# A change to a kernel

A Trainium2 kernel in raw Bass. Each change is traced through the code before it is run; then its result is given, and at the end why.

## The inputs

From the reference program:

~~~python
D_MODEL = 1024
BATCH = 1
SEQ = 512
DEPTH = 1
GRID_W = 64
CTX_LEN = 256
N_HEADS = 16
Q_RANK = 256
KV_RANK = 128
NOPE_DIM = 64
ROPE_DIM = 32
V_DIM = 64
ROPE_THETA = 10000.0
Q_BLOCK = 128
ATTN_SCALE = (NOPE_DIM + ROPE_DIM) ** -0.5
CONV_CH = D_MODEL
CONV_WIDTH = 31
CONV_HALF = CONV_WIDTH // 2
P_HEADS = 8
N_KEYS = 128
N_EXPERTS = N_KEYS * N_KEYS
P_DK = 256
P_TOPK = 16
P_CHUNK = 128
EPS = 1e-6
OFF_Q = 0
OFF_KV = Q_RANK
OFF_CONV = Q_RANK + KV_RANK + ROPE_DIM
OFF_GATE = OFF_CONV + 2 * CONV_CH
N_IN = OFF_GATE + 2 * D_MODEL
DEPTH_2 = 2
N_MIXERS = 2
N_A = (DEPTH_2 + 1) // 2
N_B = DEPTH_2 // 2
A_HEADS = 16
A_QK_DIM = 64
A_V_DIM = 64
A_KV_RANK = 256
IDX_HEADS = 8
IDX_DIM = 64
TOPK_MAX = 256
A_SPLITS = [A_HEADS * A_QK_DIM,
            A_HEADS * A_QK_DIM + A_KV_RANK,
            A_HEADS * A_QK_DIM + A_KV_RANK + IDX_HEADS * IDX_DIM,
            A_HEADS * A_QK_DIM + A_KV_RANK + IDX_HEADS * IDX_DIM + IDX_DIM]
A_IN = A_SPLITS[-1] + IDX_HEADS
def setup_inputs(seed=0):
    out = dict(first_inputs(seed))
    for name, value in second_inputs(seed + 1).items():
        if name != "x":
            out[name + "_2"] = value
    return out
def setup_inputs(seed=0):
    import zlib
    import numpy as np
    out = dict(_drawn_inputs(seed))
    spreads = {}
    factors = {'ctx': 3.555,
     'norm1_g': 5.769,
     'q_norm_g': 8.0,
     'kv_norm_g': 8.0,
     'conv_b': 6.969,
     'conv_ln_g': 5.741,
     'conv_ln_b': 8.0,
     'ada_b_2': 3.517,
     'a_kv_norm_2': 8.0,
     'b_subln_2': 8.0}
    for name, (base, spread) in spreads.items():
        noise = np.random.default_rng([zlib.crc32(name.encode()), seed]).standard_normal(out[name].shape)
        drawn = base * np.exp(spread * noise) if base else spread * noise
        out[name] = __import__('jax').numpy.asarray(drawn.astype(out[name].dtype))
    for name, factor in factors.items():
        out[name] = (out[name] * factor).astype(out[name].dtype)
    return out
~~~

## The kernel

This version passes the check below. Parts that the changes do not touch are left out, as marked.

~~~python
from contextlib import ExitStack
import numpy as np
import concourse.bass as bass
from concourse import mybir
F32 = mybir.dt.float32
F32R = mybir.dt.float32r
U32 = mybir.dt.uint32
ACT = mybir.ActivationFunctionType
ALU = mybir.AluOpType
AX = mybir.AxisListType
P = 128
D = 1024
KC = D // P
T = 512
TC = 256
TB = T // P
# ... lines 17 to 32 left out
SEL = 128
# ... lines 34 to 36 left out
LOWEST = -3.0e38
TAKEN = -1.0e38
# ... lines 39 to 45 left out
RING = 4
# ... lines 47 to 60 left out
R_DSA_IN = R_F + 45
R_DSA = R_DSA_IN + 2
R_AWO = R_DSA + 4
# ... lines 64 to 98 left out
UP_AT = {n: i for i, (kind, n) in enumerate(ORDER) if kind == "up"}
DOWN_AT = {n: i for i, (kind, n) in enumerate(ORDER) if kind == "down"}
# ... lines 101 to 120 left out
def build(nc, w_all, w_mods, w_modr, c_rows, x_t, ctx_t, pack, trig, trig_q, sub_keys, rel_bias, bias_hot, b_lambda, w_uv, out):
# ... lines 122 to 127 left out
    with ExitStack() as ctx:
# ... lines 129 to 131 left out
        def at(kb, name, shape, dt=F32):
            return nc.alloc_sbuf_tensor_at(name, shape, dt, offset=base + int(kb * 1024))
# ... lines 134 to 138 left out
        mod_up = [at(kb, f"mod_up{q}", [P, 2, MOD_UP * P]) for q, kb in enumerate((72, 88, 125.5 + 17, 125.5 + 63))]
# ... lines 140 to 148 left out
        ident = at(122.5, "ident", [P, P])
# ... lines 150 to 154 left out
        eps = at(124.375, "eps", [P, 2])
        nmax = at(124.4375, "nmax", [P, 4])
        psum_row = at(124.5, "psum_row", [P, 16])
        rrow = at(124.5625, "rrow", [P, 16])
        lam = at(124.625, "lam", [P, 8])
        shift = at(124.8125, "shift", [P, 8])
        iota = at(125, "iota", [P, P])
        S = 125.5
        ypad = at(S, "ypad", [P, KC, T + 2 * HALF_W])
        KT = [[at(S + kb + 3 * m, f"KT{x}_{m}", [P, KEYS]) for m in range(2)] for x, kb in enumerate((17, 70))]
# ... lines 165 to 175 left out
        QT = [[at(kb + 2 * m, f"QT{x}_{m}", [P, T]) for m in range(2)] for x, kb in enumerate((S + 39, 107))]
        VT = at(S + 43, "VT", [P, KEYS])
        Vk = [at(kb, f"Vk{x}", [P, 6, P]) for x, kb in enumerate((S + 46, 104))]
# ... lines 179 to 182 left out
        Pm = [at(S + kb, f"Pm{j}", [P, KEYS]) for j, kb in enumerate((49, 52, 67))]
# ... lines 184 to 202 left out
        half_i = [at(S + kb, f"half_i{m}", [P, TB, TOPK], U32) for m, kb in enumerate((28, 28.25, 29.5, 29.75))]
# ... lines 204 to 222 left out
        UV = [at(kb, f"UV{j}", [P, 2 * D]) for j, kb in enumerate((112, 48, S + 50, S + 58, S + 70, 104))]
# ... lines 224 to 226 left out
        crow1 = at(S + 8, "crow1", [P, D])
        pair_i = at(S + 66, "pair_i", [P, NS], U32)
        pair_g = at(S + 66.5, "pair_g", [P, NS])
        pair_s = at(S + 67, "pair_s", [P, NS])
        pair_w = at(S + 67.5, "pair_w", [P, NS])
        pair_a = psum_row
        KVH = at(S, "KVH", [P, 2, T], F32R)
        KVL = at(S + 4, "KVL", [P, 2, T], F32R)
        M = [None] + [at(S + 8 + 2 * b, f"M{b + 1}", [P, T], F32R) for b in range(3)]
        ident_r = at(104, "ident_r", [P, P], F32R)
        kvT = at(S + 14, "kvT", [P, 2, T])
        iqT = at(S + 18, "iqT", [P, 4, T])
        ikT = at(S + 26, "ikT", [P, T])
        iwT = at(S + 28, "iwT", [P, T])
        IW = at(S + 30, "IW", [P, TB, IDX_H])
        top8 = at(S + 30.25, "top8", [P, 4, 8])
        score = [None] + [at(S + 31 + 2 * b, f"score{b + 1}", [P, T]) for b in range(3)]
        hotz = at(S + 38, "hotz", [BUCKETS + 1, BIAS_Z])
        relb = at(S + 40.5, "relb", [BUCKETS + 1, HEADS])
        lb_sb = at(S + 34, "lb_sb", [P, 256])
        brow = at(S + 41, "brow", [HEADS, BIAS_Z])
        Tb = [at(S + 14 + 2 * j, f"Tb{j}", [P, T]) for j in range(4)]
        Qa = at(S + 46, "Qa", [P, PAIRS, T])
        Ka = at(S + 62, "Ka", [P, PAIRS, T])
        Va = [at(kb, f"Va{p}", [P, TB, P]) for p, kb in
              enumerate((S + 22, S + 24, S + 28, 106, 112, 114, 116, 118))]
        q2 = [at(kb, f"q2_{j}", [P, T]) for j, kb in enumerate((S + 22, 106))]
        k2 = [at(kb, f"k2_{j}", [P, T]) for j, kb in enumerate((S + 24, 114))]
        vT2 = at(S + 26, "vT2", [P, T])
        v2 = [at(kb, f"v2_{j}", [P, TB, P]) for j, kb in enumerate((S + 28, 118))]
        ss = [at(S + 30 + 2 * j, f"ss{j}", [P, T]) for j in range(2)]
        P2 = [at(S + kb, f"P2_{j}", [P, T]) for j, kb in enumerate((34, 36, 78, 80))]
        E2 = P2 + ss
        PT2 = [at(kb, f"PT2_{j}", [P, TB, T]) for j, kb in enumerate((S + 38, 48))]
        OH = at(S + 46, "OH", [P, KC, T], F32R)
        OL = at(S + 62, "OL", [P, KC, T], F32R)
        HH = at(S, "HH", [P, 16, T], F32R)
        HL = at(S + 32, "HL", [P, 16, T], F32R)
        Y2 = at(S + 64, "Y2", [P, KC, T])
        ps = ctx.enter_context(nc.psum_tensor("ps", [P, 8, T], F32))
        psf = ps[:].rearrange("p b t -> p (b t)")
        def bank(b, n=T):
            return psf[:, b * T:b * T + n]
        def col(name, k=0, n=1):
            c = _cols[name] + k
            return pk[:, c:c + n]
        consts_in = sem("consts_in")
        x_in, ctx_in = sem("x_in"), sem("ctx_in")
        landed = [sem(f"landed{j}") for j in range(RING)]
        hi_done, lo_done, unit_done = sem("hi_done"), sem("lo_done"), sem("unit_done")
        mod_landed = [sem(f"mod_landed{j}") for j in range(2)]
        up_in = [sem(f"up_in{q}") for q in range(4)]
        mod_rows, mod_copied, mod_ready = sem("mod_rows"), sem("mod_copied"), sem("mod_ready")
        modx_used = sem("modx_used")
        trig_in, ckv_made = sem("trig_in"), sem("ckv_made")
        crow_in, crow_done = sem("crow_in"), sem("crow_done")
        consts_made, cvec_done, cvec_zero = sem("consts_made"), sem("cvec_done"), sem("cvec_zero")
        met = {n: sem(f"met_{n}") for n in ("pe", "act", "dve")}
        sq_done, sq_used, sums_done, root_done, rinv_done = (
            sem("sq_done"), sem("sq_used"), sem("sums_done"), sem("root_done"), sem("rinv_done"))
        norm_t, norm_f, norm_lo = sem("norm_t"), sem("norm_f"), sem("norm_lo")
        centred = sem("centred")
        x_made = sem("x_made")
        in_evac_a, in_evac_d = sem("in_evac_a"), sem("in_evac_d")
# ... lines 291 to 318 left out
        ix_scored, ix_masked, masks_made = sem("ix_scored"), sem("ix_masked"), sem("masks_made")
# ... lines 320 to 323 left out
        shared = ("q_ev", "k_ev", "v_ev", "vt", "vr", "s", "mx", "ex", "pd", "tp", "te", "pv", "oh", "ol")
        att = [{n: sem(f"{n}_{a}") for n in shared + own}
# ... lines 326 to 351 left out
        def lo_ahead(dve, r, j):
            split_lo(dve, *ahead(r, j))
        def product(slot, weight_tiles, out_ap, rhs_pairs, start=True, stop=True):
            last = None
            n = len(weight_tiles)
            for x, (k, (rh, rl)) in enumerate(zip(weight_tiles, rhs_pairs)):
# ... lines 358 to 367 left out
        def pe_abreast(pe, r, banks, pairs, ready):
            pe.wait_ge(lo_done, RING * r + len(banks))
            for k in range(8):
                ready(k)
                for j, b in enumerate(banks):
# ... lines 373 to 409 left out
        def dve_total(dve, tl, total, w):
            for k in range(1, KC):
                dve.wait_ge(sq_done, tl["sq"] + k + 1)
                nc.vector.tensor_tensor(total[:, 0:w], sq[0][:, 0:w] if k == 1 else total[:, 0:w],
                                        sq[k % 2][:, 0:w], ALU.add).then_inc(sq_used, 1)
# ... lines 415 to 421 left out
        def act_root(act, tl, n, w, e, b=4):
# ... lines 423 to 425 left out
            nc.scalar.activation(root[:, 0:w], bank(b, w), ACT.Sqrt, bias=eps[:, e:e + 1],
# ... lines 427 to 497 left out
        def unfold4(b, src, used=None):
            for q in range(4):
                ins = nc.tensor.matmul(bank(b)[:, q * P:(q + 1) * P],
                                       ident[:, 32 * q:32 * q + 1].to_broadcast([P, P]), src,
# ... lines 502 to 505 left out
        def pe_turning(b, n):
            for _ in range(n):
                nc.tensor.matmul(bank(b, P), ones[:], ident[:], start=True, stop=True)
# ... lines 509 to 578 left out
        def _(sp):
# ... lines 580 to 602 left out
            with sp.Fori(2, R_MLA + 1) as r:
# ... lines 604 to 626 left out
            with sp.Fori(R_PW + 5, R_DSA_IN + 1) as r:
# ... lines 628 to 644 left out
            with sp.Fori(R_DSA_IN + 4, R_MLP1 + 1) as r:
# ... lines 646 to 659 left out
            with sp.Fori(R_DIFF + 2, ROUNDS + 1) as r:
# ... lines 661 to 667 left out
        def _(pool):
# ... lines 669 to 671 left out
            g.memset(ident[:], 0.0)
            g.memset(eps[:, 0:1], EPS1)
            g.memset(eps[:, 1:2], EPS2)
# ... lines 675 to 678 left out
            g.affine_select(out=ident[:], in_=ident[:], compare_op=ALU.not_equal, fill=1.0, base=0,
                            pattern=[[-1, P]], channel_multiplier=1).then_inc(consts_made, 1)
            with pool.Fori(0, GI) as i:
# ... lines 682 to 718 left out
            for b in range(1, TB):
                pool.wait_ge(ix_scored, b)
                blk = score[b][:, b * P:(b + 1) * P]
                g.affine_select(out=blk, in_=blk, compare_op=ALU.is_ge, fill=LOWEST, base=0,
                                pattern=[[-1, P]], channel_multiplier=1).then_inc(ix_masked, 1)
            pool.wait_ge(bias_out, 16)
            for a in range(2):
                if a:
                    pool.wait_ge(unit_done, RING * R_DIFF)
                for p in range(PAIRS):
                    for m in range(2):
                        if p >= 2:
                            pool.wait_ge(att[a]["mx"], 8 * (p - 1))
# ... lines 732 to 735 left out
        def act_root_table(act):
            nc.scalar.activation(lam[:, 6:7], eps[:, 0:1], ACT.Sqrt)
# ... lines 738 to 751 left out
        def act_post(act, tl, layer, which, k0, final):
# ... lines 753 to 757 left out
            nc.scalar.activation(root[:, 0:P], rinv[:, 2 * P:3 * P], ACT.Sqrt, bias=eps[:, 1:2]).then_inc(root_done, 1)
# ... lines 759 to 768 left out
        def unit_at(a, p, x):
            u = (2, 3)[a] * p + x
            return (R_DSA, R_DIFF)[a] + u // RING, u % RING
# ... lines 772 to 774 left out
        def act_sources(act):
            sc, A = nc.scalar, att[0]
# ... lines 777 to 781 left out
            for p in range(PAIRS):
                hi_ahead(act, *unit_at(0, p, 0))
                act.wait_ge(unit_done, unit_count(0, p, 0))
                sc.activation(Qa[:, p, :], bank(4 + p % 2), ACT.Copy, scale=SCALE2).then_inc(A["q_ev"], 1)
                if p:
                    flipped(p - 1)
                hi_ahead(act, *unit_at(0, p, 1))
                act.wait_ge(A["k_mm"], p + 1)
                sc.activation(Ka[:, p, :], bank(6), ACT.Copy).then_inc(A["k_ev"], 1)
                act.wait_ge(unit_done, unit_count(0, p, 1))
                if p:
                    act.wait_ge(A["vt"], p)
                sc.activation(vT2[:], bank(7), ACT.Copy).then_inc(A["v_ev"], 1)
            flipped(PAIRS - 1)
        def act_selected(act):
            sc, A = nc.scalar, att[0]
            def exponential(u, m):
                w, x, c = (u % TB + 1) * P, 2 * u + m, (2 * u + m) % 4
                act.wait_ge(A["mx"], x + 1)
                sc.activation(E2[x % 6][:, 0:w], E2[x % 6][:, 0:w], ACT.Exp, bias=nmax[:, c:c + 1], scale=-1.0,
                              accum_out=psum_row[:, c:c + 1]).then_inc(A["ex"], 1)
            def turned(u, m):
                p, b = u // TB, u % TB
                act.wait_ge(A["tp"], 2 * u + m + 1)
                if b % 2 == 0 and p:
                    act.wait_ge(A["pv"], 2 * p - 1 + b // 2)
                sc.activation(PT2[m][:, 0:b + 1, b * P:(b + 1) * P],
                              bank(4 + m, (b + 1) * P).rearrange("p (c k) -> p c k", k=P),
                              ACT.Copy).then_inc(A["te"], 1)
# ... lines 811 to 816 stand in the diff
            for u in range(TB * PAIRS):
                for m in range(2):
                    turned(u, m)
                if u + 2 < TB * PAIRS:
                    for m in range(2):
                        exponential(u + 2, m)
                if u % TB == 2 and u > TB:
                    heads_out(u // TB - 1)
            heads_out(PAIRS - 1)
        def act_diff(act):
            sc, A = nc.scalar, att[1]
            def key_out(p):
                act.wait_ge(unit_done, unit_count(1, p, 0))
                sc.activation(k2[p % 2][:], bank(2), ACT.Copy).then_inc(A["k_ev"], 1)
            def query_out(p):
                act.wait_ge(unit_done, unit_count(1, p, 1))
                sc.activation(q2[p % 2][:], bank(3), ACT.Copy, scale=SCALE2).then_inc(A["q_ev"], 1)
            def value_out(p):
                act.wait_ge(unit_done, unit_count(1, p, 2))
                if p:
                    act.wait_ge(A["vt"], p)
                sc.activation(vT2[:], bank(7), ACT.Copy).then_inc(A["v_ev"], 1)
            def flipped(p):
                act.wait_ge(A["vt"], p + 1)
                if p >= 2:
                    act.wait_ge(A["pv"], p - 1)
                sc.activation(v2[p % 2][:].rearrange("p c k -> p (c k)"), bank(2), ACT.Copy).then_inc(A["vr"], 1)
            def exponentials(u):
                w, c = (u % TB + 1) * P, 2 * u % 4
                for m in range(2):
                    e = E2[(2 * u + m) % 6][:, 0:w]
                    act.wait_ge(A["mx"], 2 * u + m + 1)
                    sc.activation(e, e, ACT.Exp, bias=nmax[:, c + m:c + m + 1], scale=-1.0,
                                  accum_out=psum_row[:, c + m:c + m + 1]).then_inc(A["ex"], 1)
            def turned(u):
                p, b = u // TB, u % TB
                act.wait_ge(A["tp"], u + 1)
# ... lines 854 to 861 left out
            def root_out(p):
                act.wait_ge(A["oss"], p + 1)
                sc.activation(root[:], bank(7), ACT.Sqrt, bias=eps[:, 1:2],
                              scale=1.0 / P).then_inc(A["rt"], 1)
            def head_out(p):
# ... lines 867 to 869 left out
                sc.activation(OH[:, p, :], t_sb[0][:], ACT.Copy, scale=lam[:, 5:6])
                sc.activation(f_sb[0][:], t_sb[0][:], ACT.Copy, scale=lam[:, 5:6]).then_inc(A["ort"], 1)
# ... lines 872 to 933 left out
        def _(act):
# ... lines 935 to 966 left out
            for n, (lo, w) in enumerate(((0, T), (T, TC))):
# ... lines 968 to 990 left out
            with act.Fori(1, 4) as i:
# ... lines 992 to 996 left out
            with act.Fori(0, 4) as i:
# ... lines 998 to 1031 left out
            def exponential(t):
# ... lines 1033 to 1035 left out
                sc.activation(Pm[t % 3][:], bank(2 * (t % 2), KEYS), ACT.Exp, bias=nmax[:, t % 2:t % 2 + 1],
# ... lines 1037 to 1156 left out
            sc.activation(ev, ev, ACT.Exp).then_inc(z_ready, 1)
# ... lines 1158 to 1178 left out
            with act.Fori(0, GI) as i:
# ... lines 1180 to 1261 left out
            sc.activation(lam[:, 2:4], lam[:, 0:2], ACT.Exp).then_inc(lam_exp, 1)
# ... lines 1263 to 1270 left out
        def dve_retrieve(dve, tl):
            v = nc.vector
            def pick(g, r, k0, k1, breaks):
                m = g % 2
                def splits(b):
                    for k in range(k0 + b * (k1 - k0) // breaks, k0 + (b + 1) * (k1 - k0) // breaks):
                        lo_ahead(dve, r + k // RING, k % RING)
                dve.wait_ge(sc_evac, g + 1)
                v.memset(nmax[:, 0:1], 0.0)
# ... lines 1280 to 1284 left out
                for b in range(TB):
                    v.max_index(top_i[m][:, b, 0:8], top_v[m][:, b, 0:8], src[:, b, :])
                    v.match_replace(left[:, b, :], top_v[m][:, b, 0:8], src[:, b, :], LOWEST)
# ... lines 1288 to 1301 left out
                for lo, n, x0, x1, y in ((0, WIDE, 0, 4, TOPK), (WIDE, LONG, 4, TOPK, 4)):
                    v.tensor_tensor(cand[:, :, lo:lo + n].rearrange("p b (x y) -> p b x y", y=y),
                                    top_v[0][:, :, x0:x1].unsqueeze(3).to_broadcast([P, TB, x1 - x0, y]),
                                    top_v[1][:, :, 0:y].unsqueeze(2).to_broadcast([P, TB, x1 - x0, y]), ALU.add)
# ... lines 1306 to 1311 left out
                for b in range(TB):
                    v.max_index(best_i[:, b, 0:8], best[:, b, 0:8], cand[:, b, :])
                    v.match_replace(cand2[:, b, :], best[:, b, 0:8], cand[:, b, :], LOWEST)
# ... lines 1315 to 1330 left out
                v.scalar_tensor_tensor(half_f[0][:], half_i[2][:], -12.0, half_i[0][:], ALU.add, ALU.max)
                v.scalar_tensor_tensor(half_f[1][:], best_i[:], float(WIDE), half_i[3][:], ALU.is_lt, ALU.mult)
                dve.drain()
                v.tensor_tensor(half_f[1][:], half_f[1][:], half_i[1][:], ALU.add)
                for x in range(2):
# ... lines 1336 to 1347 left out
                    v.tensor_reduce(E[x][:, :, h, :], hit[:].rearrange("p b (x y) -> p b x y", x=TOPK),
                                    AX.X, ALU.add)
                    dve.drain()
                    splits(11 + 3 * x)
            for j in range(RING):
                lo_ahead(dve, R_PQ, j)
            for i in range(1, 4):
                for j, (k0, k1, breaks) in enumerate(((0, 1, 3), (1, 6, 15), (6, 7, 3), (7, 12, 15))):
                    pick(RING * i - RING + j, R_PQ + 3 * i - 2, k0, k1, breaks)
            for j, (k0, k1, breaks) in enumerate(((0, 1, 3), (1, 10, 15), (10, 11, 3), (11, 20, 15))):
# ... lines 1358 to 1364 left out
            v.tensor_reduce(zsum[:], bv, AX.X, ALU.add)
# ... lines 1366 to 1369 left out
            for c in range(2):
                lo_ahead(dve, R_UP + 5, c)
            dve.drain()
            of = lambda m: E[m][:, TB - 1].rearrange("p h k -> p (h k)")
            v.scalar_tensor_tensor(pair_s[:], of(0), float(NK), of(1), ALU.mult, ALU.add)
# ... lines 1375 to 1378 left out
        def dve_residual_norm(dve, tl, r0, layer, which):
            v = nc.vector
            g0 = 48 * layer + 16
            v.tensor_scalar(gain[:, :, 1], MOD2[:, g0:g0 + 8], 1.0, None, ALU.add)
            dve_modulated(dve, layer, which)
            for n in range(8):
                if n or layer == 0:
                    lo_ahead(dve, r0 + n // 4, n % 4)
# ... lines 1387 to 1389 left out
                v.scalar_tensor_tensor(X[:, n, :], bank(dense_banks[r0][n % 4]), gain[:, n, 1:2], X[:, n, :], ALU.mult,
                                       ALU.add).then_inc(x_made, 1)
# ... lines 1392 to 1408 left out
        def dve_modulated(dve, layer, which):
# ... lines 1410 to 1413 left out
            v.tensor_scalar(g, MOD2[:, s0 + 8:s0 + 16], 1.0, None, ALU.add)
# ... lines 1415 to 1418 left out
            v.tensor_tensor(shift[:], shift[:], MOD2[:, s0:s0 + 8], ALU.add)
# ... lines 1420 to 1431 left out
            v.scalar_tensor_tensor(rinv[:, 2 * P:3 * P], bank(4, P), 1.0 / D, rinv[:, P:2 * P], ALU.mult,
                                   ALU.subtract).then_inc(centred, 1)
            tl["root"] += 1
            dve.wait_ge(root_done, tl["root"])
            v.reciprocal(rinv[:, 3 * P:4 * P], root[:, 0:P]).then_inc(rinv_done, 1)
            dve.wait_ge(sums_done, tl["mean"] + 3)
            tl["mean"] += 3
            tl["cen"] += final + 3
            inverse = bank(7 if which == 0 else 6)
            for k in range(KC):
                v.tensor_tensor(xk(k), xk(k), bank(6 if which == 0 else 1), ALU.subtract).then_inc(centred, 1)
                if k == 0:
                    if (layer, which) == (0, 1):
                        dve_modulated(dve, layer, which)
                    dve.wait_ge(sums_done, tl["mean"] + 1)
                if k >= 2 and not last:
                    dve_low(dve, tl, rhk, rlk, k - 2, T)
                dve.wait_ge(centred, tl["cen"] + k + 1)
                dve_scale(dve, tl, xk, k, T, inverse)
            tl["cen"] += KC
            tl["mean"] += 1
            if not last:
                for k in range(KC - 2, KC):
                    dve_low(dve, tl, rhk, rlk, k, T)
        def dve_kept(dve, c, b, k):
            nc.vector.scalar_tensor_tensor(xk(k), xk(k), col("ln_g", c + k), bank(b), ALU.mult, ALU.mult)
            dve.drain()
            nc.vector.tensor_scalar(xk(k), xk(k), col("ln_b", c + k), ALPHA, ALU.add, ALU.mult)
        def bias_block(dve, a, p, m, b):
# ... lines 1461 to 1477 stand in the diff
                v.reciprocal(rrow[:, c:c + 2], psum_row[:, c:c + 2])
                dve.drain()
                for m in range(2):
                    e = E2[(2 * u + m) % 6][:, 0:w]
                    v.tensor_scalar(e, e, rrow[:, c + m:c + m + 1], None, ALU.mult).then_inc(A["pd"], 1)
            def low(p):
# ... lines 1484 to 1497 stand in the diff
        def dve_diff(dve):
            v, A = nc.vector, att[1]
            def biased(u):
                p, b = u // TB, u % TB
                w, c = (b + 1) * P, 2 * u % 4
                if u >= 3:
                    dve.wait_ge(A["tp"], u - 2)
                for m in range(2):
                    tb = bias_block(dve, 1, p, m, b)
                    dve.wait_ge(A["s"], 2 * u + m + 1)
                    v.tensor_tensor_reduce(E2[(2 * u + m) % 6][:, 0:w], bank(m, w), tb, -1.0, -LOWEST,
                                           ALU.add, ALU.min, nmax[:, c + m:c + m + 1]).then_inc(A["mx"], 1)
            def normalised(u):
                w, c = (u % TB + 1) * P, 2 * u % 4
                p0, p1 = E2[2 * u % 6][:, 0:w], E2[(2 * u + 1) % 6][:, 0:w]
                dve.wait_ge(A["ex"], 2 * u + 2)
                v.reciprocal(rrow[:, c:c + 2], psum_row[:, c:c + 2])
                dve.drain()
                v.tensor_scalar(p1, p1, rrow[:, c + 1:c + 2], lam[:, 4:5], ALU.mult, ALU.mult)
                dve.drain()
                v.scalar_tensor_tensor(p0, p0, rrow[:, c:c + 1], p1, ALU.mult, ALU.subtract).then_inc(A["pd"], 1)
            def kept(p, n):
                for k in (2 * n, 2 * n + 1):
                    if p == 0:
                        dve_kept(dve, 8, 6, k)
            def inverse(p):
                dve.wait_ge(A["rt"], p + 1)
                v.reciprocal(rinv[:], root[:])
                dve.drain()
# ... lines 1527 to 1532 left out
            lo_ahead(dve, *unit_at(1, 0, 0))
            biased(0)
            lo_ahead(dve, *unit_at(1, 0, 1))
            lo_ahead(dve, *unit_at(1, 0, 2))
            for p in range(PAIRS):
                u, more = TB * p, p + 1 < PAIRS
                biased(u + 1)
                normalised(u)
                kept(p, 0)
                if more:
                    lo_ahead(dve, *unit_at(1, p + 1, 0))
                else:
                    lo_ahead(dve, R_BWO, 0)
                biased(u + 2)
                normalised(u + 1)
                kept(p, 1)
                if more:
                    lo_ahead(dve, *unit_at(1, p + 1, 1))
                biased(u + 3)
                normalised(u + 2)
# ... lines 1553 to 1555 left out
                normalised(u + 3)
                kept(p, 3)
                if more:
                    biased(u + 4)
                if p:
                    scaled(p - 1)
                if more:
                    lo_ahead(dve, *unit_at(1, p + 1, 2))
# ... lines 1564 to 1568 left out
        def dve_mlp(dve, tl, a, r0):
# ... lines 1570 to 1578 left out
            for i in range(2):
                for n in range(16):
                    lo_ahead(dve, r0 + i * 8 + n // 4, n % 4)
# ... lines 1582 to 1593 left out
                for n in range(16):
                    lo_ahead(dve, r0 + i * 8 + 4 + n // 4, n % 4)
                    if (i, n) == (1, 0):
                        if a == 0:
                            dve.drain()
                            v.tensor_tensor(MOD2[:, 40:48], MOD2[:, 40:48], col("ada_b", 40, 8), ALU.add)
                            dve.drain()
                        v.tensor_scalar(gain[:, :, 1], MOD2[:, g0:g0 + 8], 1.0, None, ALU.add)
# ... lines 1602 to 1606 left out
                    if n % 2:
# ... lines 1608 to 1611 left out
                        else:
                            v.tensor_tensor(Y2[:, d, :], Y2[:, d, :], bank(4 + d % 4), ALU.add).then_inc(L["acc"], 1)
                            dve.drain()
                            v.scalar_tensor_tensor(X[:, d, :], Y2[:, d, :], gain[:, d, 1:2], X[:, d, :],
                                                   ALU.mult, ALU.add).then_inc(x_made, 1)
# ... lines 1617 to 1619 left out
            if a == 0:
                v.tensor_tensor(MOD2[:, 48:96], MOD2[:, 48:96], col("ada_b", 48, 48), ALU.add)
                dve.drain()
        @block.vector
        def _(dve):
# ... lines 1625 to 1637 left out
            for c in range(2):
                v.tensor_tensor(MOD[:, :, c].rearrange("p (n j) -> p n j", n=4),
                                bank(7).rearrange("p (j n x) -> p n j x", j=4, n=4)[:, :, :, c],
                                col("b_mod", 0, MOD_UP).rearrange("p (n j) -> p n j", n=4), ALU.add)
            dve.drain()
            for c in range(2):
                v.scalar_tensor_tensor(gain[:, :, c], MOD[:, 8:16, c], 1.0, col("norm1_g", 0, 8),
                                       ALU.add, ALU.mult)
# ... lines 1646 to 1653 left out
            lo_ahead(dve, R_IN, 0)
            dve_total(dve, tl, ckvT, TC)
            for j in range(1, 3):
                lo_ahead(dve, R_IN, j)
# ... lines 1658 to 1662 left out
            lo_ahead(dve, R_IN, 3)
# ... lines 1664 to 1668 left out
            for m in range(2):
                v.tensor_tensor(KT[0][m][NOPE:QK, 0:T], t_sb[0][NOPE:QK], t_sb[1][NOPE:QK], ALU.add)
                v.tensor_copy(KT[0][m][NOPE:QK, T:KEYS], ps[NOPE:QK, 6, 0:TC])
            dve.drain().then_inc(in_evac_d, 1)
            def taps(c, lo, hi):
                for t in range(lo, min(hi, CONV_W)):
# ... lines 1675 to 1677 left out
                    if t == 0:
                        dve.wait_ge(tap_done, 32 * c)
                        ins = v.tensor_scalar(acc[:], y, w, pk[:, bass.ds(c + _cols["conv_b"], 1)],
                                              ALU.mult, ALU.add)
                    elif t == 1:
                        ins = v.tensor_scalar(acc[:], y, w, None, ALU.mult)
                    else:
                        dve.wait_ge(tap_done, 32 * c + t - 1)
                        ins = v.scalar_tensor_tensor(acc[:], y, w, acc[:], ALU.mult, ALU.add)
                    ins.then_inc(tap_done, 1)
            def store_conv(c):
                dve.wait_ge(tap_done, 32 * c + CONV_W)
                v.tensor_tensor(ypad[:, c, 0:T], f_sb[0][:], f_sb[1][:], ALU.add).then_inc(tap_done, 1)
# ... lines 1691 to 1706 left out
            lo_ahead(dve, R_CONV, 0)
            dve_rinv(dve, tl, T)
            lo_ahead(dve, R_CONV, 1)
# ... lines 1710 to 1712 left out
            lo_ahead(dve, R_CONV, 2)
            keys_scaled(0, T)
            dve_rinv(dve, tl, TC)
            lo_ahead(dve, R_CONV, 3)
# ... lines 1717 to 1719 left out
            for u in range(28):
                i, j = u // RING, u % RING
                lo_ahead(dve, R_CONV + 1 + i, j)
# ... lines 1723 to 1728 left out
            def rotated(p):
# ... lines 1730 to 1740 left out
                for m in range(2):
                    rows = slice(ROPE * m, ROPE * m + ROPE)
                    ins = v.tensor_tensor(QT[p % 2][m][NOPE:QK], t_sb[0][rows], t_sb[1][rows], ALU.add)
                ins.then_inc(rot_done if p else gen_out, 1)
            def largest(t):
                dve.wait_ge(s_done, t + 1)
                v.tensor_reduce(nmax[:, t % 2:t % 2 + 1], bank(2 * (t % 2), KEYS), AX.X, ALU.max,
# ... lines 1748 to 1752 left out
            def normalised(p):
                dve.wait_ge(head_step, 4 * p + 3)
                v.tensor_tensor(head_sc[:], bank(6), head_in[:], ALU.mult).then_inc(head_step, 1)
# ... lines 1756 to 1768 left out
            for t in range(BLOCKS):
# ... lines 1770 to 1772 left out
                if n == 3 and p:
                    normalised(p - 1)
# ... lines 1775 to 1778 left out
                if n == 5:
                    lo_ahead(dve, R_MLA + p // RING, p % RING)
# ... lines 1781 to 1785 left out
            normalised(PAIRS - 1)
# ... lines 1787 to 1793 left out
            for n in range(8):
                lo_ahead(dve, R_WO + n // 4, n % 4)
# ... lines 1796 to 1809 left out
            v.tensor_tensor(MODX[:, 0:WO_MODS], MODX[:, 0:WO_MODS], col("b_mod", MOD_UP, WO_MODS), ALU.add)
# ... lines 1811 to 1823 left out
            for n in range(8):
# ... lines 1825 to 1828 left out
                lo_ahead(dve, R_PW + n // 4, n % 4)
# ... lines 1830 to 1833 left out
                v.tensor_tensor(Mg[:, n, :], Mg[:, n, :], f_sb[0][:], ALU.add).then_inc(pw_evac, 1)
# ... lines 1835 to 1837 left out
            v.scalar_tensor_tensor(gain[:, :, 0], MODX[:, 16:24], 1.0, col("norm2_g", 0, 8), ALU.add, ALU.mult)
            for n in range(8):
                lo_ahead(dve, R_OUT + n // 4, n % 4)
                out_mod(8 + n)
                dve.wait_ge(unit_done, RING * R_OUT + n + 1)
                v.scalar_tensor_tensor(X[:, n, :], bank(n % 4), MODX[:, n:n + 1], X[:, n, :],
                                       ALU.mult, ALU.add).then_inc(out_evac, 1)
# ... lines 1845 to 1849 left out
            for c in range(2, RING):
                lo_ahead(dve, R_UP + 5, c)
            iob = iota[:].unsqueeze(1).to_broadcast([P, 8, P])
            def hots(i, n):
                for s in range(n):
# ... lines 1855 to 1861 left out
                    if s % 2:
                        lo_ahead(dve, i + R_G, s // 2)
            with dve.Fori(0, GI) as i:
                hots(i, 8)
            for c in range(RING):
                lo_ahead(dve, R_G + GI, c)
# ... lines 1868 to 1892 left out
            def gathered(n):
                dve.wait_ge(pair_ready, 2 * n + 2)
                row, w = UV[n % UV_RING][:, D:2 * D], pair_w[:, n:n + 1]
                if n:
                    dve.wait_ge(acc_done, n)
                    ins = v.scalar_tensor_tensor(Y[:], row, w, Y[:], ALU.mult, ALU.add)
# ... lines 1899 to 1901 left out
            for i in range(STEPS):
                if i in DOT_AT:
                    dot(DOT_AT[i])
                lo_ahead(dve, R_F + i // RING, i % RING)
# ... lines 1906 to 1918 left out
            for k in range(KC):
                dve.wait_ge(rows_tp, k + 2)
                v.scalar_tensor_tensor(X[:, k, :], bank(k), MODX[:, 24 + k:25 + k], X[:, k, :],
                                       ALU.mult, ALU.add).then_inc(x_made, 1)
            v.tensor_tensor(MOD2[:, 0:16], MOD2[:, 0:16], col("ada_b", 0, 16), ALU.add)
            dve.drain()
            v.scalar_tensor_tensor(gain[:, :, 0], MOD2[:, 8:16], 1.0, col("final_g", 0, 8), ALU.add, ALU.mult)
# ... lines 1926 to 1934 left out
            for n in range(8):
                lo_ahead(dve, R_DSA_IN + n // 4, n % 4)
                if n == 0:
                    dve.wait_ge(crow_in, 64)
                dve.wait_ge(mod_landed[n % 2], 16 * (OUT_MODS // 2 + n // 2 + 1))
                for x in range(2):
                    m = tl["mod"]
                    row = mod_two[n % 2][:, x, :]
                    v.scalar_tensor_tensor(row, row, 1.0, crow2[:], ALU.mult, ALU.mult,
                                           accum_out=MODX[:, m:m + 1]).then_inc(modx_used, 1)
                    tl["mod"] += 1
            dve.drain()
            v.tensor_tensor(MOD2[:, 16:40], MOD2[:, 16:40], col("ada_b", 16, 24), ALU.add)
            dve.wait_ge(iw_tp, 1)
            v.tensor_copy(IW[:].rearrange("p b h -> p (b h)"), bank(5, TB * IDX_H))
            dve_rinv(dve, tl, T)
            for k in range(2):
                dve_scale(dve, tl, lambda x: kvT[:, x, :], k, T)
            for b in range(1, TB):
                w = (b + 1) * P
                if b == 2:
                    for k in range(2):
                        dve_low(dve, tl, lambda x: KVH[:, x, :], lambda x: KVL[:, x, :], k, T)
                for h in range(IDX_H):
                    n = (b - 1) * IDX_H + h
                    dve.wait_ge(ix_relu, n + 1)
                    if h == 0:
                        v.tensor_scalar(score[b][:, 0:w], sq[n % 2][:, 0:w], IW[:, b, h:h + 1], None,
                                        ALU.mult).then_inc(ix_add, 1)
                    else:
                        v.scalar_tensor_tensor(score[b][:, 0:w], sq[n % 2][:, 0:w], IW[:, b, h:h + 1],
                                               score[b][:, 0:w], ALU.mult, ALU.add).then_inc(ix_add, 1)
# ... lines 1967 to 1986 stand in the diff
            dve_post(dve, tl, 0, 1, 0, 5)
            dve.wait_ge(tables_in, 64)
            for x in range(2):
                v.tensor_tensor(ss[0][:, 64 * x:64 * x + 64], lb_sb[:, 128 * x:128 * x + 64],
                                lb_sb[:, 128 * x + 64:128 * x + 128], ALU.mult)
            dve.drain()
            v.tensor_reduce(lam[:, 0:2], ss[0][:, 0:128].rearrange("p (a b) -> p a b", a=2), AX.X,
                            ALU.add).then_inc(lam_exp, 1)
            dve.wait_ge(lam_exp, 2)
            v.tensor_tensor(lam[:, 4:5], lam[:, 2:3], lam[:, 3:4], ALU.subtract)
            v.tensor_scalar(lam[:, 5:6], col("b_subln"), 1.0 - LAM_INIT, None, ALU.mult)
            dve.drain()
            v.tensor_scalar(lam[:, 4:5], lam[:, 4:5], LAM_INIT, None, ALU.add)
            dve.drain()
            dve_diff(dve)
            dve_residual_norm(dve, tl, R_BWO, 1, 0)
            dve_mlp(dve, tl, 1, R_MLP2)
            dve_post(dve, tl, 1, 1, 0, 5)
        def pe_sources(pe):
            A, main, kv = att[0], slab(RH, RL), slab(KVH, KVL, 0, 2)
            def flip(p):
                pe.wait_ge(A["v_ev"], p + 1)
                if p == 0:
                    pe.wait_ge(ix_relu, (TB - 1) * IDX_H)
                elif p >= 2:
                    pe.wait_ge(A["vr"], p - 1)
                for c in range(TB):
                    ins = nc.tensor.transpose(bank(2 + p % 2)[:, c * P:(c + 1) * P],
                                              vT2[:, c * P:(c + 1) * P], ident[:])
                ins.then_inc(A["vt"], 1)
            for p in range(PAIRS):
                if p >= 2:
                    pe.wait_ge(A["q_ev"], p - 1)
                pe_unit(pe, *unit_at(0, p, 0), 4 + p % 2, main).then_inc(unit_done, 1)
                if p:
                    flip(p - 1)
                r, j = unit_at(0, p, 1)
                pe.wait_ge(lo_done, RING * r + j + 1)
                if p:
                    pe.wait_ge(A["k_ev"], p)
                product(j, (0, 1), bank(6), kv).then_inc(A["k_mm"], 1)
                if p:
                    pe.wait_ge(A["v_ev"], p)
                product(j, (2, 3), bank(7), kv).then_inc(unit_done, 1)
            flip(PAIRS - 1)
        def pe_selected(pe):
            A, mm = att[0], nc.tensor.matmul
            def scores(u):
                p, b = u // TB, u % TB
                w, o = (b + 1) * P, 2 * (u % 2)
                if u == 0:
                    pe.wait_ge(A["q_ev"], PAIRS)
# ... lines 2039 to 2045 stand in the diff
                    rows = slice(64 * m, 64 * m + 64)
                    ins = mm(bank(o + m, w), Qa[rows, p, b * P:(b + 1) * P], Ka[rows, p, 0:w],
                             start=True, stop=(b == 0))
                    if b == 0:
                        ins.then_inc(A["s"], 1)
                if b:
                    for m in range(2):
                        mm(bank(o + m, w), ident_r[:], M[b][:, 0:w], start=False, stop=True).then_inc(A["s"], 1)
            def turn(u, m):
                b, x = u % TB, 2 * u + m
                pe.wait_ge(A["pd"], x + 1)
                if u:
                    pe.wait_ge(A["te"], x - 1)
                for c in range(b + 1):
                    ins = nc.tensor.transpose(bank(4 + m)[:, c * P:(c + 1) * P],
                                              E2[x % 6][:, c * P:(c + 1) * P], ident[:])
                ins.then_inc(A["tp"], 1)
            def values(p, g):
                pe.wait_ge(A["te"], 8 * p + 4 * g + 4)
                if g == 0 and p >= 2:
                    pe.wait_ge(A["ol"], p - 1)
                for c in range(2 * g + 2):
                    lo, hi = max(c, 2 * g) * P, (2 * g + 2) * P
                    for m in range(2):
                        rows = slice(64 * m, 64 * m + 64)
                        ins = mm(ps[rows, 6 + p % 2, lo:hi], Va[p][:, c, rows], PT2[m][:, c, lo:hi],
                                 start=(c == 0), stop=(c == 2 * g + 1))
                ins.then_inc(A["pv"], 1)
            scores(0)
# ... lines 2075 to 2083 left out
        def pe_diff(pe, tl):
            A, mm = att[1], nc.tensor.matmul
# ... lines 2086 to 2106 left out
            def flip(p):
                pe.wait_ge(A["v_ev"], p + 1)
                pe.wait_ge(A["k_ev"], p + 1)
                for c in range(TB):
                    ins = nc.tensor.transpose(bank(2)[:, c * P:(c + 1) * P],
                                              vT2[:, c * P:(c + 1) * P], ident[:])
                ins.then_inc(A["vt"], 1)
            def scores(u):
# ... lines 2115 to 2118 left out
                if u:
                    pe.wait_ge(A["mx"], 2 * u)
# ... lines 2121 to 2125 left out
            def turn(u):
# ... lines 2127 to 2130 left out
                for c in range(b + 1):
                    ins = nc.tensor.transpose(bank(4 + u % 2)[:, c * P:(c + 1) * P],
                                              E2[2 * u % 6][:, c * P:(c + 1) * P], ident[:])
                ins.then_inc(A["tp"], 1)
# ... lines 2135 to 2144 left out
            def out_part(n, lo, hi):
                if lo == 0:
# ... lines 2147 to 2151 left out
                    else:
                        pe.wait_ge(A["mx"], 2 * TB * PAIRS)
# ... lines 2154 to 2248 left out
        def _(pe):
# ... lines 2250 to 2263 left out
            for j in range(4):
                ins = nc.tensor.transpose(bank(7)[:, j * P:(j + 1) * P], mrow[:, j * P:(j + 1) * P], ident[:])
# ... lines 2266 to 2289 left out
            with pe.Fori(1, 4) as i:
# ... lines 2291 to 2296 left out
            with pe.Fori(1, 4) as i:
# ... lines 2298 to 2304 left out
            def piece(p, k, b):
# ... lines 2306 to 2318 left out
                else:
                    if k == 6:
                        pe.wait_ge(gen_out, 8 * p + 6)
                    for c in range(4) if k == 6 else range(4, 6):
                        ins = nc.tensor.transpose(bank(b)[:, c % 4 * P:(c % 4 + 1) * P],
                                                  VT[:, c * P:(c + 1) * P], ident[:])
# ... lines 2325 to 2339 left out
            def turn(t, x):
# ... lines 2341 to 2343 left out
                for c in range(3):
                    ins = nc.tensor.transpose(bank(4 + x)[:, c * P:(c + 1) * P],
                                              Pm[t % 3][:, (3 * x + c) * P:(3 * x + c + 1) * P], ident[:])
# ... lines 2347 to 2360 left out
            def inverse_rows(p):
                pe.wait_ge(head_step, 4 * p + 2)
                for q in range(4):
                    for m in range(2):
                        c = 8 * (p % 2) + 4 * (q // 2) + 2 * m + q % 2
                        ins = mm(ps[VD * m:VD * m + VD, 6, q * P:(q + 1) * P],
                                 rrow[:, c:c + 1].to_broadcast([P, VD]), ident[:], start=True, stop=True)
# ... lines 2368 to 2495 left out
            for m in range(3):
                for b in range(NB):
                    ins = nc.tensor.transpose(bank(4 + m)[:, b * P:(b + 1) * P],
                                              E[m][:, b].rearrange("p h k -> p (h k)"), ident[:])
# ... lines 2500 to 2514 left out
            with pe.Fori(0, GI) as i:
# ... lines 2516 to 2518 left out
            for k in range(KC):
                o = bank(4 + k // 4)[:, k % 4 * P:(k % 4 + 1) * P]
                mm(o, RH[:, k, ND:T].bitcast(F32), ident[:], start=True, stop=False)
                ins = mm(o, RL[:, k, ND:T].bitcast(F32), ident[:], start=False, stop=True)
            ins.then_inc(rows_tp, 1)
            for i, (kind, n) in enumerate(ORDER):
# ... lines 2525 to 2529 left out
            for k in range(KC):
                if k % 4 == 0:
                    pe.wait_ge(rows_out, 2 + NB * (k // 4) + NB)
                for b in range(TB):
                    ins = nc.tensor.transpose(bank(k)[:, b * P:(b + 1) * P],
                                              (Z[b] if b < NB else Y)[:, k * P:(k + 1) * P], ident[:])
# ... lines 2536 to 2546 left out
            for b in range(TB):
                ins = nc.tensor.transpose(bank(5)[:, b * IDX_H:(b + 1) * IDX_H],
                                          iwT[0:IDX_H, b * P:(b + 1) * P], ident[0:IDX_H, 0:IDX_H])
# ... lines 2550 to 2568 left out
            pe_dense8(pe, R_AWO, slab(RH, RL), tl, att[0]["ol"])
# ... lines 2570 to 2688 left out
~~~

## The check

Each version is built for the chip and then run in the instruction-level simulator with its race detector on. The run must end, and the outputs must be finite and agree with the reference within bounds. A version can fail by a data race, a semaphore race, a deadlock, NaN or inf, wrong values, a read of memory that it has not written, or a refusal by the build. The simulator fills memory that was never written with NaN and refuses most reads of bytes that still belong to an earlier tile. The race detector takes semaphore waits and drains, with what follows from them, as order. Queue order serves between TensorE's matmuls and transposes, except in the row-tile case below; on another engine it does not order a compute instruction's write after an earlier compute instruction's read, whatever the distance. It also counts as data races, when nothing orders them, two engines on one PSUM bank and 32-partition quadrant, reads included; two matmuls from different row tiles of one tiling mode into one bank and quadrant; and two Pool instructions in which different Q7 cores both read or both write the same 16 partitions, the cores being counted from each operand's start partition. A wait on an engine's compute instruction covers its earlier compute instructions. Most reads of SBUF or PSUM bytes last written under another tensor's name are refused, padding included.

## Change 1, to the kernel above

~~~diff
--- before.py
+++ after.py
@@ -811,6 +811,7 @@
             def heads_out(p):
                 act.wait_ge(A["pv"], 2 * p + 2)
                 sc.activation(RH[:, p, :], bank(6 + p % 2), ACT.Copy).then_inc(A["oh"], 1)
+            sc.activation(lam[:, 6:7], eps[:, 0:1], ACT.Exp)
             for u in range(2):
                 for m in range(2):
                     exponential(u, m)
@@ -1461,17 +1462,21 @@
             if b == 0:
                 dve.wait_ge(bias_in[2 * (p % 2) + m], 64 * a + 16 * (p // 2) + 16)
             return Tb[2 * (p % 2) + m][:, (TB - 1 - b) * P:TB * P]
+        def dve_biased(dve, u, m):
+            A = att[0]
+            p, b = u // TB, u % TB
+            w, x, c = (b + 1) * P, 2 * u + m, (2 * u + m) % 4
+            tb = bias_block(dve, 0, p, m, b)
+            dve.wait_ge(A["s"], x + 1)
+            if u >= 3:
+                dve.wait_ge(A["tp"], x - 5)
+            nc.vector.tensor_tensor_reduce(E2[x % 6][:, 0:w], bank(x % 4, w), tb, -1.0, -LOWEST,
+                                           ALU.add, ALU.min, nmax[:, c:c + 1]).then_inc(A["mx"], 1)
+        def dve_first(dve):
+            for m in range(2):
+                dve_biased(dve, 0, m)
         def dve_selected(dve):
             v, A = nc.vector, att[0]
-            def biased(u, m):
-                p, b = u // TB, u % TB
-                w, x, c = (b + 1) * P, 2 * u + m, (2 * u + m) % 4
-                tb = bias_block(dve, 0, p, m, b)
-                dve.wait_ge(A["s"], x + 1)
-                if u >= 3:
-                    dve.wait_ge(A["tp"], x - 5)
-                v.tensor_tensor_reduce(E2[x % 6][:, 0:w], bank(x % 4, w), tb, -1.0, -LOWEST,
-                                       ALU.add, ALU.min, nmax[:, c:c + 1]).then_inc(A["mx"], 1)
             def normalised(u):
                 w, c = (u % TB + 1) * P, 2 * u % 4
                 dve.wait_ge(A["ex"], 2 * u + 2)
@@ -1484,14 +1489,18 @@
                 dve.wait_ge(A["oh"], p + 1)
                 v.tensor_tensor(RL[:, p, :], bank(6 + p % 2), RH[:, p, :].bitcast(F32),
                                 ALU.subtract).then_inc(A["ol"], 1)
-            for u in range(2):
-                for m in range(2):
-                    biased(u, m)
+            for m in range(2):
+                dve_biased(dve, 1, m)
             for u in range(TB * PAIRS):
-                normalised(u)
+                if u % TB != 2:
+                    normalised(u)
+                if u % TB == 1:
+                    normalised(u + 1)
                 if u + 2 < TB * PAIRS:
                     for m in range(2):
-                        biased(u + 2, m)
+                        dve_biased(dve, u + 2, m)
+                if u in (TB, 2 * TB, 3 * TB):
+                    lo_ahead(dve, R_DSA + 3, u // TB)
                 if u % TB == 3 and u > TB:
                     low(u // TB - 1)
             low(PAIRS - 1)
@@ -1967,20 +1976,25 @@
                     dve.wait_ge(ix_add, n + 1)
                 dve.drain().then_inc(ix_scored, 1)
             dve.wait_ge(ix_masked, TB - 1)
-            with dve.Fori(0, SEL // 8 // RING) as i:
+            v.tensor_copy(ident_r[:], ident[:])
+            def best8(r, j, ahead_too=True):
+                for b in range(1, TB):
+                    v.max(top8[:, b, :], score[b][:, 0:(b + 1) * P])
+                dve.drain()
+                for b in range(1, TB):
+                    v.match_replace(score[b][:, 0:(b + 1) * P], top8[:, b, :], score[b][:, 0:(b + 1) * P], TAKEN)
+                if ahead_too:
+                    lo_ahead(dve, r, j)
+                dve.drain()
+            with dve.Fori(0, SEL // 8 // RING - 1) as i:
                 for j in range(RING):
-                    for b in range(1, TB):
-                        v.max(top8[:, b, :], score[b][:, 0:(b + 1) * P])
-                    dve.drain()
-                    for b in range(1, TB):
-                        v.match_replace(score[b][:, 0:(b + 1) * P], top8[:, b, :], score[b][:, 0:(b + 1) * P], TAKEN)
-                    lo_ahead(dve, i + R_DSA, j)
-                    dve.drain()
+                    best8(i + R_DSA, j)
+            for j in range(RING):
+                best8(R_DSA + 3, j, j == 0)
+            dve_first(dve)
             for b in range(1, TB):
                 v.tensor_scalar(M[b][:, 0:(b + 1) * P], score[b][:, 0:(b + 1) * P], TAKEN, NEG,
-                                ALU.not_equal, ALU.mult)
-            v.tensor_copy(ident_r[:], ident[:])
-            dve.drain().then_inc(masks_made, 1)
+                                ALU.not_equal, ALU.mult).then_inc(masks_made, 1)
             dve_selected(dve)
             dve_residual_norm(dve, tl, R_AWO, 0, 0)
             dve_mlp(dve, tl, 0, R_MLP1)
@@ -2039,7 +2053,8 @@
                     pe.wait_ge(A["k_ev"], PAIRS)
                 if u == 1:
                     pe.wait_ge(A["vr"], PAIRS)
-                    pe.wait_ge(masks_made, 1)
+                if 1 <= u < TB:
+                    pe.wait_ge(masks_made, b)
                 if u >= 2:
                     pe.wait_ge(A["mx"], 2 * u - 2)
                 for m in range(2):
~~~

### Trace

1. The diff, hunk by hunk.
- ACT gains a one-column Exp from `eps[:, 0:1]` into `lam[:, 6:7]` before its first exponentials.
- `biased` becomes `dve_biased`. `dve_first` runs it for u=0, m=0,1, touching E2[0], E2[1], PSUM banks 0 and 1, nmax columns 0 and 1, and the semaphores bias_in, "s" and "mx".
- `dve_selected` now starts from u=1. `normalised(u)` for u%4==2 moves one trip earlier. Three `lo_ahead(R_DSA + 3, 1..3)` calls go to trips u=4, 8 and 12.
- The selection loop becomes `best8`: three Fori trips of four, then four unrolled. The `ident_r` copy moves ahead of it, and `dve_first` runs before the three mask instructions, each of which now increments masks_made.
- TensorE waits `masks_made >= b` for u=1..3.

2. The added Exp. `lam[:, 6:7]` is the scratch column that `act_root_table` also writes from the same `eps[:, 0:1]`. Later code uses lam columns 0 to 5, so nothing printed consumes column 6. An Exp from SBUF to SBUF is legal on ACT.

3. Selection count. SEL // 8 = 16 and RING = 4, so the Fori makes 3 trips of 4, which is 12, and the tail adds 4, giving 16. Each `best8` drains between max and match_replace and again at its end, so the scores are complete when `dve_first` begins.

4. `ident_r`, 512 bytes at 104. The copy is a plain DVE copy into F32R. Va at 106 and upward does not overlap it. TensorE's first use is at u=1, after masks_made >= 1. That increment sits on a later DVE compute instruction, and a wait on a compute instruction covers earlier compute instructions of that engine. Whether some unprinted buffer holds 104 during the selection cannot be seen.

5. masks_made. The three tensor_scalar instructions bring it to 1, 2 and 3 in queue order. Scores for u=1, 2, 3 wait for 1, 2, 3 and read M[1], M[2], M[3]. From u=4 on, the wait at u=3 already covers all three masks. The counts fit.

6. Does `dve_first` wait for something that itself waits on DVE? It needs "s" >= 1 and 2, which `scores(0)` increments after q_ev and k_ev reach PAIRS. At b=0 no mask matmul is issued, so masks_made is not required. q_ev and k_ev need all 16 source units, the last four of which are in round R_DSA + 3. The calls for j=1..3 of that round are deferred, so the question is how far `ahead` looks. Its body is left out. In `dve_diff`, `biased(0)` runs after only `unit_at(1, 0, 0)`, yet its scores need the query, which is unit x=1. So the call reaches at least one unit beyond its argument. The exact distance is not printed, and no deadlock can be concluded.

7. Where does `dve_first` write, given that scores are still to be read? The printed offsets:
- `score = [None] + [at(S + 31 + 2 * b, ...) for b in range(3)]` puts score1 at S+31..33, score2 at S+33..35 and score3 at S+35..37 (KiB).
- `P2 = [at(S + kb, ...) for j, kb in enumerate((34, 36, 78, 80))]` and `E2 = P2 + ss` put E2[0] at S+34 and E2[1] at S+36.
For u=0, w = 128 columns, or 512 bytes. m=0 writes S+34..S+34.5, which is score2 columns 256 to 383. m=1 writes S+36..S+36.5, which is score3 columns 256 to 383.

8. Are those score columns still live? After `dve_first`, the mask loop reads `score[b][:, 0:(b + 1) * P]`. For b=1 it reads score1 columns 0 to 255, S+31..S+32, untouched. For b=2 it reads score2 columns 0 to 383, S+33..S+34.5, whose last 512 bytes are E2[0]. For b=3 it reads all of score3, including the 512 bytes of E2[1]. Both are live.

9. Does anything order these accesses? Between the E2[0] write and the b=2 read DVE has the m=1 reduce and the b=1 mask, with no drain and no wait on "mx". The Trainium skill's Vector engine page says that back-to-back DVE instructions do not make a same-engine read-after-write safe without a semaphore. That is one unordered pair.

10. The other engine. ACT's `exponential(0, 0)` waits `A["mx"] >= 1`, which the E2[0] write itself increments, and then rewrites E2[0] in place. DVE goes on to the b=2 mask without waiting for "ex"; its first wait on "ex" is in `normalised(0)`, after the masks. ACT's write to S+34..S+34.5 and DVE's read of score2 there are therefore unordered in both directions. The same holds for E2[1] and score3. In the old order the masks came first and ended in `dve.drain().then_inc(masks_made, 1)`, before any `biased`, so the overlap was harmless.

11. Other consequences of the same bytes. They were last written as P2_0 or P2_1, so a read through score2 or score3 would also be refused as another tensor's data. Otherwise the 128 diagonal columns of M[2] and 128 columns of M[3] would be computed from negated scores or exponentials. Both follow from the access that races.

12. The remaining `dve_selected` order. At u=1, `normalised(1)` is followed by `normalised(2)`, which waits "ex" >= 6. ACT issues `exponential(2, m)` after `turned(0, m)`, which needs "pd" from `normalised(0)`, and after "mx" 5 and 6, which `dve_biased(2, m)` supplied on trip u=0. No cycle shows. rrow columns 2u%4 are 2 and 0 in turn, as before.

13. Weighing. The overlap of E2[0] and E2[1] with score2 and score3 is fixed by the printed offsets and is met on every run that reaches the masks. The accesses lack a drain on DVE and any order against ACT, so a data race is the expected report. The foreign-data refusal on the same read is the close alternative, and a hang through the deferred splits is less likely.

Verdict before the run: it fails with a data race (chance of passing: 4 in 100).

### Result

The version failed with a data race.

~~~text
RaceCondition: Single-core race (core 0)
READ(score2_239) without proper synchronization with prior op WRITE(P2_0_268) which is Activation instruction #1669, but this READ is only synchronized with Activation instructions through #1666.
Prior Instruction I-5551 : ACT Activation wait:S[mx_dsa]>=1 out=[dt.float32@P2_0_268_set:[[512, 128], [1, 128]], dt.float32@psum_row_88_set:[[16, 128], [1, 1]]] in=[dt.float32@P2_0_268_set:[[512, 128], [1, 128]], dt.float32@nmax_87_set:[[4, 128], [1, 1]], -1, 0] func=ActivationFunctionType.Exp  update:S[ex_dsa]++1
Current Instruction I-12144 : DVE TensorScalarPtr out=[dt.float32r@M2_229_set:[[512, 128], [1, 384]]] in=[dt.float32@score2_239_set:[[512, 128], [1, 384]], -100000000000000000000000000000000000000, -1000000000000000000000000000000] op0=AluOpType.not_equal reverse0=False op1=AluOpType.mult reverse1=False apply_transpose=False is_tensor_scalar_addr=False is_scalar_tensor_tensor=False is_tensor_tensor_scan=False negate_second_output=False  update:S[masks_made]++1
~~~

## Trying a fix

Steps 7, 8 and 10 found this: the P2_0 write is ACT #1669 on `mx_dsa`, the score2 read is DVE's b=2 mask, synchronized only through #1666. The first pair needs bytes outside the scores; the second, moved there, must follow all masks.

~~~diff
--- before.py
+++ after.py
@@ -256,5 +256,5 @@
         v2 = [at(kb, f"v2_{j}", [P, TB, P]) for j, kb in enumerate((S + 28, 118))]
         ss = [at(S + 30 + 2 * j, f"ss{j}", [P, T]) for j in range(2)]
-        P2 = [at(S + kb, f"P2_{j}", [P, T]) for j, kb in enumerate((34, 36, 78, 80))]
+        P2 = [at(S + kb, f"P2_{j}", [P, T]) for j, kb in enumerate((78, 80, 34, 36))]
         E2 = P2 + ss
         PT2 = [at(kb, f"PT2_{j}", [P, TB, T]) for j, kb in enumerate((S + 38, 48))]
@@ -1996,4 +1996,5 @@
                 v.tensor_scalar(M[b][:, 0:(b + 1) * P], score[b][:, 0:(b + 1) * P], TAKEN, NEG,
                                 ALU.not_equal, ALU.mult).then_inc(masks_made, 1)
+            dve.drain()
             dve_selected(dve)
             dve_residual_norm(dve, tl, R_AWO, 0, 0)
~~~

E2[0] and E2[1] now lie at S+78 and S+80, clear of all scores, so `dve_first` may precede the masks. E2[2] and E2[3] take S+34 and S+36, and the drain places those writes after every mask read. No total grows. The risk is an unprinted tenant of S+78 to S+82 still live at u=0, or one in the second attention whose release counted on the old order. Neither looks likely. Chance of passing: 80 in 100.

The patched version passed the check.

The run confirms that the moved slots and the drain together pass the simulator's check; no run tested the drain alone, and the patched version was not run on a chip. The patch cures the fault and keeps the order that the change wanted: `dve_first` still precedes the masks, and neither its writes nor ACT's rewrites of E2[0] and E2[1] touch the scores. The drain orders the u=1 reduces, which now write at S+34 and S+36, after the mask reads. Their wait on "s" covers only the b=1 mask, through `masks_made`.

## Why change 1 failed

The deciding rule is that between two engines only waits and drains, with what follows from them, make order. The check states it for its race detector. Before the change, the mask instructions had read their scores and were drained before any `biased`, so the bytes that E2[0] and E2[1] share with the scores were dead when they were rewritten.

A chip would be harmed: the offsets show `dve_biased` overwriting live scores before the masks read them, so values not equal to `TAKEN` would mask selected keys (not run).

The trace in hindsight. The forecast of a data race was right. Steps 7, 8 and 10 decided it and hold: the offsets, the live columns and ACT's early rewrite.

Step 9 stretches its citation: the Trainium skill's Vector engine page says that one intervening DVE operation removes the stale read, while two intervene here, and the message does not name that pair. Step 11's refusal for foreign bytes was not reached; it and step 9's pair are gone in the patched version. Step 6 rested on the left-out body of `ahead`; the patched version keeps the deferred calls and does not hang, which settles that doubt for the simulator.

To carry over. When work is moved ahead of a loop that still reads a buffer, compare the byte ranges of the moved writes, including in-place rewrites by another engine that they release, with everything that loop has yet to read.
